# A change to a kernel

A Trainium2 kernel in raw Bass. Each change is traced through the code before it is run; then its result is given, and at the end why.

## The inputs

From the reference program:

~~~python
D_MODEL = 1024
BATCH = 1
SEQ = 256
DEPTH = 2
SSD_HEADS = 16
SSD_HEAD_DIM = 64
D_SSD = SSD_HEADS * SSD_HEAD_DIM
SSD_GROUPS = 2
SSD_STATE = 128
SSD_CONV = 4
SSD_CHUNK = 256
CONV_DIM = D_SSD + 2 * SSD_GROUPS * SSD_STATE
ATT_HEADS = 8
ATT_HEAD_DIM = 128
D_ATT = ATT_HEADS * ATT_HEAD_DIM
IDX_HEADS = 8
IDX_HEAD_DIM = 64
TOPK_MAX = 256
Q_BLOCK = 128
ROPE_THETA = 500000.0
ATT_ROPE_DIM = ATT_HEAD_DIM // 4
IDX_ROPE_DIM = IDX_HEAD_DIM // 4
D_MIX = D_SSD + D_ATT
D_FF = 2816
EPS = 1e-6
MIX_SPLITS = (D_SSD, CONV_DIM, SSD_HEADS, D_ATT, D_ATT, D_ATT,
              IDX_HEADS * IDX_HEAD_DIM, IDX_HEAD_DIM, IDX_HEADS)
SPLIT_POINTS = tuple(int(p) for p in np.cumsum(MIX_SPLITS)[:-1])
D_IN_PROJ = sum(MIX_SPLITS)
GRID_W = 64
CTX_LEN = 256
HEAD_DIM = 64
CONV_W = 512
CONV_K = 31
NA_HEADS = 8
NA_W = NA_HEADS * HEAD_DIM
NA_KH_MAX = 8
NA_KW = 16
NA_QCW = 16
NA_KCW = 32
NA_NCB = GRID_W // NA_QCW
GQA_Q_HEADS = 8
GQA_KV_HEADS = 2
N_BRANCH = 3
NEG = -1e30
def setup_inputs(seed=0):
    out = dict(first_inputs(seed))
    for name, value in second_inputs(seed + 1).items():
        if name != "x":
            out[name + "_2"] = value
    return out
def setup_inputs(seed=0):
    import zlib
    import numpy as np
    out = dict(_drawn_inputs(seed))
    spreads = {}
    factors = {'ssd_norm': 2.9,
     'norm_ffn2': 4.273,
     'final_norm': 2.768,
     'b_mod_2': 4.257,
     'norm1_g_2': 6.229,
     'norm2_g_2': 2.67,
     'conv_b_2': 8.0,
     'conv_ln_g_2': 6.093,
     'conv_ln_b_2': 8.0,
     'na_rpb_2': 8.0,
     'q_norm_g_2': 8.0,
     'k_norm_g_2': 8.0}
    for name, (base, spread) in spreads.items():
        noise = np.random.default_rng([zlib.crc32(name.encode()), seed]).standard_normal(out[name].shape)
        drawn = base * np.exp(spread * noise) if base else spread * noise
        out[name] = jnp.asarray(drawn.astype(out[name].dtype))
    for name, factor in factors.items():
        out[name] = (out[name] * factor).astype(out[name].dtype)
    return out
~~~

## The kernel

This version passes the check below. Parts that the changes do not touch are left out, as marked.

~~~python
from contextlib import ExitStack
import concourse.bass as bass
from concourse import mybir
F32 = mybir.dt.float32
F32R = mybir.dt.float32r
I32 = mybir.dt.int32
ALU = mybir.AluOpType
ACT = mybir.ActivationFunctionType
AX = mybir.AxisListType
P = 128
D = 1024
T = 256
# ... lines 13 to 19 left out
SSD_H, SSD_P = 16, 64
# ... lines 21 to 73 left out
        fills = out.setdefault(slot, [])
# ... lines 75 to 128 left out
    for fills in FILLS.values():
# ... lines 130 to 149 left out
PAIRS = SSD_H // 2
# ... lines 151 to 236 left out
        self.name, self.i, self.layer, self.end = name, i, layer, end
        self.slot, self.use, self.before = slot, use, before
# ... lines 239 to 246 left out
def plan_pieces():
    out, held, uses, mixed, mixed1 = [], {}, [0] * NW, 0, 0
    up_held, released = {}, list(range(-NW, 0))
    def add(name, i, layer, end, slot):
# ... lines 251 to 253 left out
    for l in range(DEPTH):
        second, turned = None, False
        for n, (name, i, end) in enumerate(LAYER1):
# ... lines 257 to 268 left out
            add(name, i, l, ("third", end[1] + l * 2 * THIRDS) if isinstance(end, tuple) else end + l * ITEMS1, slot)
# ... lines 270 to 292 left out
    for layer in range(DEPTH):
        pieces, item_end = layer2_pieces(item, layer)
        split, base = 0, (len(out) - begun) % NW
        for n, (name, i, end) in enumerate(pieces):
            if n >= MIX2_PIECES:
                add(name, i, layer, end, order[(len(out) - begun) % NW])
                continue
            add(name, i, layer, end, order[(base + n % MIX2_SLOTS) % NW])
# ... lines 301 to 320 left out
def program(nc, g, out):
    with ExitStack() as ctx:
        address = {}
        def sb(name, cols, dt=F32):
            address[name] = -(-nc.sbuf_base // 32) * 32
            return ctx.enter_context(nc.sbuf_tensor(name, [P, cols], dt))
        def sem(name):
            return ctx.enter_context(nc.semaphore(name))
        ring = sb("ring", NW * SLOT)
        xT = sb("xT", 2 * KD * T)[:, :].rearrange("p (h c t) -> p h c t", h=2, c=KD)
        hT_flat = sb("hT", 2 * KD * T)
        hT = hT_flat[:, :].rearrange("p (h c t) -> p h c t", h=2, c=KD)
        sq_flat = sb("sq", 2 * KD * T)
        sq = sq_flat[:, :].rearrange("p (h c t) -> p h c t", h=2, c=KD)
        R = sb("R", 12288)
        Q = sb("Q", 6144)
        G = sb("G", 3584)
        A2 = sb("A2", 2048)
        gkT = sb("gkT", 512)
        bias_na = sb("bias_na", 2 * T)[:, :].rearrange("p (b j) -> p b j", b=2)
        params = sb("params", PARAM_TILES * P)
        modraw = sb("modraw", DEPTH * 96)
        ident = sb("ident", P)
        ones = sb("ones", P)
        tri = sb("tri", 2 * T)[:, :].rearrange("p (s l) -> p s l", s=2)
        caus = sb("caus", 2 * T)[:, :].rearrange("p (s l) -> p s l", s=2)
        namask = sb("namask", T)
        gain_qk = sb("gain_qk", DEPTH * 2 * HD)[:, :].rearrange("p (l k d) -> p l k d", l=DEPTH, k=2)
        rows16 = sb("rows16", 6 * SSD_H)
# ... lines 350 to 355 stand in the diff
            return G[:, 0:KD * T].rearrange("p (h c t) -> p h c t", h=1, c=KD)
        sq_sum = G[:, KD * T:KD * T + 2 * T]
        slots = [ring[:, i * SLOT:(i + 1) * SLOT] for i in range(NW)]
        def over(name, place, start, cols):
            return nc.alloc_sbuf_tensor_at(name, [P, cols], F32R, offset=address[place] + 4 * start)[:, :]
        uppers = [over("upper0", "Q", 0, SLOT), over("upper1", "sq", 0, SLOT), over("upper2", "sq", SLOT, SLOT)]
        uppers1 = uppers + [over("upper3", "R", 7216, SLOT), over("upper4", "R", 9264, SLOT), over("upper5", "R", 0, SLOT)]
        whole = (address["A2"] - address["sq"]) // 4
        over_uppers = nc.alloc_sbuf_tensor_at("over_uppers", [P, whole], F32R, offset=address["sq"])
        over_ring = nc.alloc_sbuf_tensor_at("over_ring", [P, NW * SLOT], F32R, offset=address["ring"])
        col = {name: (address[name] - address["sq"]) // 4 for name in ("sq", "R", "Q", "G")}
        UPPER_HALVES = [(col["Q"], col["Q"] + 1024), (col["sq"], col["sq"] + 1024), (col["sq"] + 2048, col["sq"] + 3072),
                        (col["R"] + 7216, col["R"] + 8240), (col["R"] + 9264, col["R"] + 10288), (col["R"], col["R"] + 1024),
                        (col["R"] + 5168, col["R"] + 9264), (col["R"] + 10288, col["G"])]
        def two_at(span, cols, a, b, n=PC):
            return bass.AP(span, a, [[cols, P], [b - a, 2], [1, n]])
        def parts1(piece):
            if piece.name not in ("qidx", "qkv"):
                w = piece.width
                return uppers1[piece.up][:, 0:w], lowers[piece.slot][:, 0:w], slots[piece.slot][:, 0:w]
            at = piece.slot * SLOT
            return (two_at(over_uppers, whole, *UPPER_HALVES[piece.up], SLOT // 2),
                    two_at(over_ring, NW * SLOT, at, at + SLOT // 2, SLOT // 2),
                    slots[piece.slot].rearrange("p (a n) -> p a n", a=2))
        lowers = [over(f"lower{i}", "ring", i * SLOT, SLOT) for i in range(NW)]
        h_pair = over("h_pair", "hT", 0, 2 * KD * T).rearrange("p (c e t) -> p c e t", c=KD, e=2)
        h_up, h_low = h_pair[:, :, 0, :], h_pair[:, :, 1, :]
        h_whole = hT_flat[:, :].rearrange("p (c e t) -> p c e t", c=KD, e=2)[:, :, 1, :]
        hid_pair = over("hid_pair", "R", 0, 2 * KF * T).rearrange("p (c e t) -> p c e t", c=KF, e=2)
        hid_up, hid_low = hid_pair[:, :, 0, :], hid_pair[:, :, 1, :]
        hid_whole = R[:, 0:2 * KF * T].rearrange("p (c e t) -> p c e t", c=KF, e=2)[:, :, 1, :]
        XP = 260
        xraw = R[:, 0:KC1 * XP].rearrange("p (c t) -> p c t", c=KC1)
        assert address["bias_na"] == address["gkT"] + 4 * 512
        mod_rows = [R[:, 2048:3072], nc.alloc_sbuf_tensor_at("mod_rows1", [P, 1024], F32, offset=address["gkT"])[:, :]]
        xconv = R[:, 3120:3120 + KC1 * T].rearrange("p (c t) -> p c t", c=KC1)
        xtok = R[:, 6192:6192 + 2 * D].rearrange("p (s n) -> p s n", s=2)
        cbm = R[:, 8240:8240 + 1024].rearrange("p (g s l) -> p g s l", g=2, s=2)
        IW = 648
        idxt = R[:, 9264:9264 + 2 * IW].rearrange("p (s n) -> p s n", s=2)
        qiT = R[:, 10560:10560 + 1024].rearrange("p (c t) -> p c t", c=4)
        kiT = R[:, 11584:11584 + T]
        qkv = Q[:, :].rearrange("p (s n) -> p s n", s=2)
        qT = sq_flat[:, 0:2048].rearrange("p (h t) -> p h t", h=ATT_H)
        kT = sq_flat[:, 2048:4096].rearrange("p (h t) -> p h t", h=ATT_H)
        zT = xT[:, 1]
        ysT = R[:, 0:2048].rearrange("p (c t) -> p c t", c=KD)
        ys_pair = over("ys_pair", "hT", 0, 2 * KD * T).rearrange("p (c e t) -> p c e t", c=KD, e=2)
        ya_pair = over("ya_pair", "R", 3120, 2 * KD * T).rearrange("p (c e t) -> p c e t", c=KD, e=2)
        relu_buf = G[:, 0:1024].rearrange("p (b n) -> p b n", b=2)
        score = [G[:, 1024:1152], G[:, 1152:1408]]
# ... lines 407 to 413 stand in the diff
        def sm(i):
            return (A2[:, 0:512], A2[:, 512:1024], G[:, 2048:2560])[i % 3]
        def sm2(j, e):
            i = 2 * (j % 2) + e
            return A2[:, 512 * i:512 * (i + 1)]
        pT2 = [v.rearrange("p s l -> p (s l)") for v in (caus, tri)]
        pT = [A2[:, 1024 + 512 * i:1024 + 512 * (i + 1)] for i in range(2)]
        glu = [A2[:, 512 * i:512 * (i + 1)] for i in range(3)]
        naqT, nakT = [Q[:, 2048 * i:2048 * (i + 1)].rearrange("p (c t) -> p c t", c=4) for i in range(2)]
        nav = Q[:, 4096:6144].rearrange("p (s n) -> p s n", s=4)
        gate = R[:, 0:4096].rearrange("p (c t) -> p c t", c=KD)
        y2 = R[:, 4096:8192].rearrange("p (c t) -> p c t", c=KD)
        cin_pitch = 2 * (HALO + T) + 2 * HALO + 2
        cin = R[:, 4096:4096 + KC2 * cin_pitch].rearrange("p (c t) -> p c t", c=KC2)
        cout = R[:, 8192:10240].rearrange("p (c t) -> p c t", c=KC2)
        lnsq = R[:, 4096:6144].rearrange("p (c t) -> p c t", c=KC2)
        lroot = R[:, 6400:6912]
        naoT = G[:, 0:2048].rearrange("p (c t) -> p c t", c=KC2)
        goT = Q[:, 0:2048].rearrange("p (c t) -> p c t", c=KC2)
        h2_whole = [v.rearrange("p (c t) -> p c t", c=KD) for v in (sq_flat[:, 0:2048], R[:, 10240:12288])]
        h2_up = over("h2_up", "hT", 0, 2 * KD * T).rearrange("p (h c t) -> p h c t", h=2, c=KD)
        half_apart = (address["R"] - address["sq"]) // 4 + 10240
# ... lines 436 to 439 left out
        def chunks_over(name, place, start, c=KC2):
            return over(name, place, start, c * 2 * T).rearrange("p (c t) -> p c t", c=c)
        y2_up, y2_low = chunks_over("y2_up", "hT", 0, KD), chunks_over("y2_low", "R", 4096, KD)
        uppers2 = lowers
        branch_low = [chunks_over("cout_low", "R", 8192), chunks_over("na_low", "G", 0), chunks_over("g_low", "Q", 0)]
        cout_up = [over(f"cout_up{c}", place, start, 2 * T)
                   for c, (place, start) in enumerate((("G", 2048), ("G", 3072), ("R", 7168), ("R", 7680)))]
# ... lines 447 to 453 left out
        h2_early = G[:, 0:KD * T].rearrange("p (c t) -> p c t", c=KD)
        gqT = sq_flat[:, 2048:4096].rearrange("p (c t) -> p c t", c=4)
        gtok = G[:, 0:2560].rearrange("p (s n) -> p s n", s=4)
        gvtok = G[:, 2560:3072].rearrange("p (s n) -> p s n", s=4)
# ... lines 458 to 494 left out
        M = psum[4:8]
# ... lines 496 to 503 left out
        landed = [sem(f"weights_landed{i}") for i in range(NW)]
        gemm_filled = sem("gemm_filled")
        pair_free = [sem("pair_free0"), sem("pair_free1")]
        ident_landed, consts_landed = sem("ident_landed"), sem("consts_landed")
        params_landed, gains_landed = sem("params_landed"), sem("gains_landed")
        pos_float, small_filled, params_ready = sem("pos_float"), sem("small_filled"), sem("params_ready")
        trig_ready, angles_ready = sem("trig_ready"), sem("angles_ready")
        cc_ready, cc_zeroed = sem("cc_ready"), sem("cc_zeroed")
        x_landed, ctx_landed = sem("x_landed"), sem("ctx_landed")
        stage_free = sem("stage_free")
        x_turned, x_ready, ctx_ready = sem("x_turned"), sem("x_ready"), sem("ctx_ready")
        sq_ready, ssq_filled, root_ready = sem("sq_ready"), sem("ssq_filled"), sem("root_ready")
        h_ready, h_scaled = sem("h_ready"), sem("h_scaled")
        up_ready, low_ready, third_used = sem("up_ready"), sem("low_ready"), sem("third_used")
        h_whole_ready, h_up_ready, hid_up_ready = sem("h_whole_ready"), sem("h_up_ready"), sem("hid_up_ready")
        glu_ready, hid_ready = sem("glu_ready"), sem("hid_ready")
        silu_ready, hid_whole_ready = sem("silu_ready"), sem("hid_whole_ready")
        x_half, first_bank = sem("x_half"), sem("first_bank")
        sq_sum_step, r_ready, gate_scaled, glu_scaled = (sem(n) for n in (
            "sq_sum_step", "r_ready", "gate_scaled", "glu_scaled"))
        dve_done, pool_done = sem("dve_done"), sem("pool_done")
        pad_ready, conv_ready, xconv_ready = sem("pad_ready"), sem("conv_ready"), sem("xconv_ready")
# ... lines 526 to 531 stand in the diff
            "mix_r_ready", "r_col_filled", "r_col_ready", "first_tap", "z_ready"))
        ys_whole_ready, ys_up_ready, ya_up_ready = (sem(n) for n in ("ys_whole_ready", "ys_up_ready", "ya_up_ready"))
        xtok_filled, xtok_ready = sem("xtok_filled"), sem("xtok_ready")
        cb_filled, cb_ready = sem("cb_filled"), sem("cb_ready")
        csrow_filled, seg_ready, decay_ready, mt_ready = (sem(n) for n in (
            "csrow_filled", "seg_ready", "decay_ready", "mt_ready"))
        y_filled, y_evicted, y_gated = sem("y_filled"), sem("y_evicted"), sem("y_gated")
        ysq_ready, yssq_filled, yroot_ready, ys_ready = (sem(n) for n in (
            "ysq_ready", "yssq_filled", "yroot_ready", "ys_ready"))
        roped_idx, roped_qk = sem("roped_idx"), sem("roped_qk")
        idxT_filled, idxT_ready, qkT_filled, qkT_ready = (sem(n) for n in (
            "idxT_filled", "idxT_ready", "qkT_filled", "qkT_ready"))
        logit_filled, relu_ready, score_step = sem("logit_filled"), sem("relu_ready"), sem("score_step")
        s_filled, s_masked, nmx_ready, exp_ready, p_ready, s_free = (sem(n) for n in (
            "s_filled", "s_masked", "nmx_ready", "exp_ready", "p_ready", "s_free"))
        pT_filled, pT_ready, o_filled, o_ready = (sem(n) for n in ("pT_filled", "pT_ready", "o_filled", "o_ready"))
        rp_landed, rp_zero, rp_stored, bias_ready = (sem(n) for n in ("rp_landed", "rp_zero", "rp_stored", "bias_ready"))
        bias_landed = [sem("bias_landed0"), sem("bias_landed1")]
        gsq_ready, gss_ready, groot_ready, g_normed, roped_g = (sem(n) for n in (
            "gsq_ready", "gss_ready", "groot_ready", "g_normed", "roped_g"))
        gT_filled, gT_ready, kv_ready = sem("gT_filled"), sem("gT_ready"), sem("kv_ready")
        cin_pad, cout_ready = sem("cin_pad"), sem("cout_ready")
# ... lines 554 to 559 left out
        x_root = G[:, 2048:2304]
# ... lines 561 to 636 left out
        def split1_low(eng, pos):
# ... lines 638 to 640 left out
            eng.tensor_tensor(low, weight, up.bitcast(F32), ALU.subtract).then_inc(low1_ready, 1)
        def split2_low(eng, pos):
            piece = PIECES[pos]
            eng.wait_ge(up2_ready, piece.n + 1)
            eng.tensor_tensor(lowers[piece.slot], slots[piece.slot], uppers2[piece.up].bitcast(F32), ALU.subtract)\
# ... lines 646 to 675 left out
        for l in range(DEPTH):
            for i, name, place, start in ((0, "norm_ffn1", "hT", 0), (1, "norm_ffn2", "Q", 2048)):
                h_here = over(f"h_pair{2 * l + i}", place, start, 2 * KD * T).rearrange("p (c e t) -> p c e t", c=KD, e=2)
# ... lines 679 to 695 left out
        def _(sp):
# ... lines 697 to 749 left out
                if at == 2:
                    const_dmas()
                src, k, cols = source(piece.name, piece.i, piece.layer)
                if piece.before is not None:
                    ended(sp, piece.before)
                dst = slots[piece.slot][:, 0:k * cols].rearrange("p (k n) -> p k n", k=k)
                if piece.name == "glu":
                    for e in range(2):
                        sp.dma_start(dst[:, :, 128 * e:128 * (e + 1)], src[:, :, e, :]).then_inc(landed[piece.slot], 16)
                    continue
                if piece.name == "dk":
                    for first, at, n in ((0, COL_DT, DK_KW), (DK_KW, COL_KI, N_KW)):
                        sp.dma_start(dst[:, :, first:first + n], src[:, :, at:at + n]).then_inc(landed[piece.slot], 16)
                    continue
                if piece.name == "branch_c":
                    for e in range(2):
                        sp.dma_start(dst[HD * e:HD * (e + 1)], src[e]).then_inc(landed[piece.slot], 16)
                    continue
                sp.dma_start(dst, src).then_inc(landed[piece.slot], 16)
            for s in range(2):
                sp.wait_ge(out_ready, s + 1)
                sp.dma_start(out_rows[:, s, 0:512], stage[:, s, 0:512]).then_inc(stored, 16)
            sp.wait_ge(stored, 64)
        @block.gpsimd
        def _(pool):
            pool.memset(csT, 0.0).then_inc(csT_zeroed, 1)
            pool.memset(rp_pad[0:120, :, :], 0.0).then_inc(rp_zero, 1)
            pool.wait_ge(rp_zero, 1)
            pool.dma_start(rp_raw[0:120],
                           g["na_rpb_2"].rearrange("l h r c -> (l h r) c").rearrange("(s p) c -> p s c", p=120))\
                .then_inc(rp_landed, 16)
            pool.wait_ge(rp_landed, 16)
            pool.tensor_copy(rp_pad[0:120, :, 48:48 + RPB_C], backwards(rp_raw[0:120])).then_inc(rp_zero, 1)
            pool.wait_ge(rp_zero, 2)
            pool.dma_start(rpb_scratch.rearrange("(s p) c -> p s c", p=120), rp_pad[0:120, :, :])\
                .then_inc(rp_stored, 16)
            pool.wait_ge(rp_stored, 16)
            def add_squares(n, m):
                for i in range(1, 4):
                    pool.wait_ge(sq_ready, 4 * n + i + 1)
                    if i > 1:
                        pool.wait_ge(sq_sum_step, 3 * m + i - 1)
                    pool.tensor_tensor(sq_sum, G[:, 0:2 * T] if i == 1 else sq_sum, G[:, 2 * T * i:2 * T * (i + 1)],
                                       ALU.add).then_inc(sq_sum_step, 1)
            def add_pairs(n, pairs, src, done):
                for i in range(1, pairs):
                    pool.wait_ge(sq_ready, 4 * n + i + 1)
                    if i > 1:
                        pool.wait_ge(pair_sum_step, done + i - 1)
                    pool.tensor_tensor(sq_sum.rearrange("p (c t) -> p c t", c=2), src[:, 0:2, :] if i == 1 else
                                       sq_sum.rearrange("p (c t) -> p c t", c=2), src[:, 2 * i:2 * i + 2, :],
                                       ALU.add).then_inc(pair_sum_step, 1)
# ... lines 802 to 811 left out
            def rotate(x1, x2, cos, sin, tmp, chain, ready):
# ... lines 813 to 816 left out
                chain(pool.tensor_tensor(x1, tmp[0], tmp[1], ALU.subtract))
                return pool.tensor_tensor(x2, tmp[2], tmp[3], ALU.add).then_inc(ready, 1)
# ... lines 819 to 855 left out
            for layer in range(DEPTH):
# ... lines 857 to 895 left out
                for n in range(NA_UNITS):
# ... lines 897 to 900 left out
                    pool.tensor_tensor(bias_na[:, n % 2, :], bias_na[:, n % 2, :], namask[:, :], ALU.add)\
# ... lines 902 to 904 left out
                for b in range(1, 3):
                    for m in range(KD):
# ... lines 907 to 909 left out
                        pool.tensor_tensor(y2[:, m, 0:nT], y2[:, m, 0:nT], gate[:, m, 0:nT], ALU.add)\
# ... lines 911 to 922 left out
        def _(act):
            act.dma_start(ident[:, :], g["c_ident"]).then_inc(ident_landed, 16)
# ... lines 925 to 1018 left out
            def gained(f, i, x_done):
# ... lines 1020 to 1022 left out
                act.activation(G[:, 2 * T * i:2 * T * (i + 1)].rearrange("p (c t) -> p c t", c=2),
                               xT[:, 0, 2 * i:2 * i + 2, :], ACT.Square).then_inc(sq_ready, 1)
            def mix_gained(l, i, x_done):
# ... lines 1026 to 1029 left out
                act.activation(G[:, 2 * T * i:2 * T * (i + 1)].rearrange("p (c t) -> p c t", c=2),
# ... lines 1031 to 1147 left out
            for l in range(DEPTH):
# ... lines 1149 to 1266 left out
                for i in range(PAIRS):
                    act.wait_ge(seg_ready, l * PAIRS + i + 1)
                    act.activation(mt[i % 2], mt[i % 2], ACT.Exp).then_inc(decay_ready, 1)
                    if i == PAIRS - 2:
                        y_squares(0)
                    if i == PAIRS - 1:
                        root_table()
                        y_root(0)
                    for e in range(2):
                        take_fills("head", 2 * i + e)
                        if (i, e) == (PAIRS - 1, 0):
# ... lines 1278 to 1566 left out
        def _(pe):
# ... lines 1568 to 1578 left out
            def turned(x_in):
                for j in range(4):
                    for n in range(4):
                        c, s = 2 * j + n // 2, n % 2
                        mm = pe.transpose(M[j][:, 128 * n:128 * (n + 1)], x_in[:, s, 128 * c:128 * (c + 1)],
                                          ident[:, :])
# ... lines 1585 to 1663 left out
            def ffn(f, h_before, between=None):
                for p in range(FF_IN_PIECES):
                    it = f.item + p
                    bank = start_item(it)
                    if f.n == 0 and p == 3:
                        pe.wait_ge(pos_float, 1)
                        pe.transpose(M[2][:, 0:2], pos_row, ident[0:2, 0:2]).then_inc(small_filled, 1)
# ... lines 1671 to 1692 left out
                    if p == 0 and f.n == 0:
                        pe.wait_ge(params_landed, 16 * len(param_dmas()[1]))
                        for n in range(1, PARAM_TILES):
                            rows_ = min(P, N_PARAM - P * n)
                            mm = pe.transpose(M[1][:, 128 * (n - 1):128 * (n - 1) + rows_], prow[0:rows_, n, :],
                                              ident[0:rows_, 0:rows_])
# ... lines 1699 to 1736 left out
            def out_chunks(it, n, h_before, at, third):
                chunks = {(3, 0): (0, 1), (3, 1): (2, 3, 4, 5), (3, 2): (6, 7)}.get((at, third), ())
                sums = start_item(it) if 0 in chunks else pair[it % 2]
                for c in chunks:
# ... lines 1741 to 1751 left out
                    for s in range(2):
                        mm = pe.transpose(M[2 * s + q][:, off:off + 128], hT[:, 0, c, 128 * s:128 * (s + 1)], ident[:, :])
# ... lines 1754 to 1782 left out
            def attention(u0, n, s_mm, o_mm, after):
                for i in range(n + 3):
# ... lines 1785 to 1789 left out
                    if 2 <= i < n + 2:
# ... lines 1791 to 1794 left out
                        for q in range(UNIT_W // 128):
                            block = slice(128 * q, 128 * (q + 1))
                            mm = pe.transpose(M[2][:, block], sm(j)[:, block], ident[:, :])
# ... lines 1798 to 1804 left out
            def pair_attention(u0, masked, o0, pairs, s_mm, o_mm, after, steps):
                for i in range(steps):
# ... lines 1807 to 1817 left out
                    if i % 2 == 0:
                        if j >= 2:
                            pe.wait_ge(o_ready, o0 + j - 1)
                        for e in range(2):
                            pe.wait_ge(p_ready, u0 + 2 * (j - 1) + e + 1)
                            for q in range(4):
                                o = 256 * (q % 2) + 128 * (q // 2) if kind.endswith("c") else 128 * q
                                mm = pe.transpose(M[2 + e][:, o:o + 128], sm2(j - 1, e)[:, 128 * q:128 * (q + 1)],
                                                  ident[:, :])
# ... lines 1827 to 1835 left out
            pe.transpose(M[0][:, 0:128], prow[:, 0, :], ident[:, :]).then_inc(small_filled, 1)
            def turn_index(l):
                pe.wait_ge(roped_idx, (l * 4 + 4))
                for n in range(3):
                    for q in range(4 if n < 2 else 2):
                        c, s = 2 * n + q // 2, q % 2
                        mm = pe.transpose(M[n][:, 128 * q:128 * (q + 1)], idxt[:, s, 128 * c:128 * (c + 1)],
                                          ident[:, :])
                    mm.then_inc(idxT_filled, 1)
            for l in range(DEPTH):
# ... lines 1846 to 1851 left out
                for name, count in MIX_ORDER[:-1]:
                    for i in range(count):
                        if name == "dkT":
                            pe.wait_ge(dkT_ready, l + 1)
                            bank = start_item(mix + n)[0]
                            for s in range(2):
                                mm = pe.transpose(bank[:, DK * s:DK * (s + 1)], dkT[:, 128 * s:128 * (s + 1)], ident[:, :])
# ... lines 1859 to 1876 left out
                        else:
# ... lines 1878 to 1881 left out
                            elif n == 1:
                                pe.wait_ge(mix_r_ready, l + 1)
                                for s in range(2):
                                    mm = pe.matmul(M[1][:, s:s + 1], root[:, 128 * s:128 * (s + 1)], ident[:, 0:1],
# ... lines 1886 to 1896 left out
                def fill(kind, i):
                    for what, n in FILLS.get((kind, i), ()):
# ... lines 1899 to 1909 left out
                        else:
# ... lines 1911 to 1914 left out
                            for c in range(8):
                                mm = pe.transpose(bank[c // 4][:, 128 * (c % 4):128 * (c % 4 + 1)],
                                                  mod_rows[n % 2][:, 128 * c:128 * (c + 1)], ident[:, :])
# ... lines 1918 to 1937 left out
                for n in range(4):
# ... lines 1939 to 1941 left out
                    for c in range(4):
                        mm = pe.transpose(M[(n + 1) % 4][:, 128 * c:128 * (c + 1)],
                                          xconv[:, 4 * q + c, 128 * s:128 * (s + 1)], ident[:, :])
                    mm.then_inc(xtok_filled, 1)
                pe.wait_ge(xtok_ready, (l * 4 + 2))
                for e in range(2):
                    o = T * e
                    pe.matmul(M[2][0:PAIRS, o:o + T], adt[:, 0, e:SSD_H:2], tri[:, 0, :], start=True, stop=False)
                    mm = pe.matmul(M[2][0:PAIRS, o + 128:o + T], adt[:, 1, e:SSD_H:2], tri[:, 1, 128:T],
# ... lines 1951 to 1953 left out
                for gr in (1, 0):
                    if gr == 0:
                        pe.wait_ge(xtok_ready, (l * 4 + 4))
                    for s in range(2):
                        mm = pe.matmul(M[gr][:, T * s:T * (s + 1)], xconv[:, 8 + gr, 128 * s:128 * (s + 1)],
                                       xconv[:, 10 + gr, :], start=True, stop=True)
                    mm.then_inc(cb_filled, 1)
                def y_sums(gr):
                    pe.wait_ge(ysq_ready, l * 2 + gr + 1)
                    for c in range(4):
                        mm = pe.matmul(yssq[gr], ones[:, :], zT[:, 4 * gr + c, :], start=c == 0, stop=c == 3)
                    mm.then_inc(yssq_filled, 1)
                def turn_qk(j):
                    if j >= 3:
                        pe.wait_ge(qkT_ready, l * 8 + j - (2 if j < 6 else 1))
                    for q in range(4):
                        c, s = 2 * j + q // 2, q % 2
                        mm = pe.transpose(qk_bank(j)[:, 128 * q:128 * (q + 1)], qkv[:, s, 128 * c:128 * (c + 1)],
                                          ident[:, :])
                    mm.then_inc(qkT_filled, 1)
                for i in range(PAIRS + 1):
                    if i < PAIRS:
# ... lines 1976 to 1986 stand in the diff
                        fill("head", 2 * i)
                    if i >= 1:
                        c = i - 1
                        pe.wait_ge(mt_ready, l * PAIRS + c + 1)
                        if c >= 2:
                            pe.wait_ge(y_evicted, l * PAIRS + c - 1)
                        bank = M[2 + c % 2]
                        for s in range(2):
                            for e in range(2):
                                r = SSD_P * e
                                mm = pe.matmul(bank[r:r + SSD_P, 128 * s:T], xtok[:, s, 128 * c + r:128 * c + r + SSD_P],
                                               mt[c % 2][:, e, T * s:T * s + T - 128 * s], start=s == 0, stop=s == 1)
                        mm.then_inc(y_filled, 1)
                    if i < PAIRS:
                        fill("head", 2 * i + 1)
                pe.wait_ge(roped_qk, l * 2 + 2)
                pe.wait_ge(seg_ready, l * PAIRS + PAIRS)
                for j in range(5):
                    if j == 2:
                        pe.wait_ge(y_evicted, l * PAIRS + PAIRS)
                    turn_qk(j)
                y_sums(1)
# ... lines 2009 to 2042 left out
            for layer in range(DEPTH):
# ... lines 2044 to 2093 left out
                for j in range(5):
                    if j == 4:
                        pe.wait_ge(gT_ready, 5 * layer + 1)
                    for s in range(2 * nh if j < 4 else 4):
                        mm = pe.transpose(M[j % 4][:, 128 * s:128 * (s + 1)], gtok[:, s, 128 * j:128 * (j + 1)],
                                          ident[:, :])
# ... lines 2100 to 2162 left out
        def _(dve):
# ... lines 2164 to 2177 left out
            def angles():
                dve.wait_ge(small_filled, 3)
                dve.tensor_copy(pos_col, M[2][:, 0:2]).then_inc(params_ready, 1)
                dve.wait_ge(params_ready, 3)
                for s in range(2):
                    start(dve.tensor_scalar(angle[:, 0, s, :], freq_row, pos_col[:, s:s + 1], None, ALU.mult))
                start.settle()
                for k, quarter in ((1, 0.0), (3, 0.25)):
                    start(dve.tensor_scalar(angle[:, k], angle[:, 0], 1 / TWO_PI, quarter, ALU.mult, ALU.add))
                start.settle()
                for k in (1, 3):
                    start(dve.tensor_scalar(angle[:, k], angle[:, k], ROUND, None, ALU.add))
                start.settle()
                for k in (1, 3):
                    start(dve.tensor_scalar(angle[:, k], angle[:, k], -ROUND, None, ALU.add))
                start.settle()
                for part in (TP1, TP2, TP3):
                    for k in (1, 3):
                        src = angle[:, 0] if part == TP1 else angle[:, k + 1]
                        start(dve.scalar_tensor_tensor(out=angle[:, k + 1], in0=angle[:, k], scalar=-part, in1=src,
                                                       op0=ALU.mult, op1=ALU.add))
                    start.settle()
                start(dve.tensor_scalar(angle[:, 4], angle[:, 4], TWO_PI / 4, None, ALU.add))
                start.settle()
# ... lines 2202 to 2207 stand in the diff
                start.settle()
                assert start.n == DVE_START, start.n
            def mix_gained_low(l, i):
                for c in (2 * i, 2 * i + 1):
                    dve.wait_ge(h1_up_ready, l * KD + c + 1)
                    dve.scalar_tensor_tensor(out=h_low[:, c, :], in0=xT[:, 0, c, :], scalar=pcol("norm_mix", c, l, KD),
                                             in1=h_up[:, c, :].bitcast(F32), op0=ALU.mult, op1=ALU.subtract)\
                       .then_inc(h_ready, 1)
            def context():
                for j in range(4):
                    dve.wait_ge(x_turned, 4 + j + 1)
                    dve.tensor_copy(xT[:, 1, 2 * j:2 * j + 2, :], M[j][:, :].rearrange("p (c t) -> p c t", c=2))\
                       .then_inc(ctx_ready, 1)
            def modulation():
                step = Chain(dve, mod_step)
                b0, _ = PARAMS["b_mod_2"]
                bias = params[:, b0:b0 + 96].rearrange("p (l c) -> p l c", l=DEPTH)
                evicted(dve, (DEPTH - 1) * ITEMS1 + FILL_ITEM["turn", MOD_TURNS - 1])
                for layer in range(DEPTH):
                    step(dve.tensor_tensor(mod[:, layer], mod[:, layer],
                                           bias[:, layer].unsqueeze(2).broadcast_to([P, 48, 2]), ALU.add))
                step.settle()
                for layer in range(DEPTH):
                    step(dve.tensor_scalar(mod[:, layer, 16:24, :], mod[:, layer, 16:24, :], 0.5, None, ALU.mult))
                    for c in (8, 32):
                        step(dve.tensor_scalar(mod[:, layer, c:c + 8, :], mod[:, layer, c:c + 8, :], 1.0, None, ALU.add))
# ... lines 2234 to 2243 left out
            def split_low(f, p):
# ... lines 2245 to 2247 left out
                dve.tensor_tensor(f.lower(p)[:, 0:n], slot[:, 0:n], f.upper(p)[:, 0:n].bitcast(F32), ALU.subtract)\
# ... lines 2249 to 2257 left out
            def gained_low(f, i):
                for c in (2 * i, 2 * i + 1):
                    dve.wait_ge(h_up_ready, (f.n * KD + (c + 1)))
                    dve.scalar_tensor_tensor(out=f.h[:, c, 1, :], in0=xT[:, 0, c, :], scalar=f.gain(c),
                                             in1=f.h[:, c, 0, :].bitcast(F32), op0=ALU.mult, op1=ALU.subtract)\
                       .then_inc(h_ready, 1)
            def hidden_low(f, q):
                dve.wait_ge(hid_up_ready, f.hidden(q))
                dve.tensor_tensor(hid_of(hid_low, q), hid_of(hid_whole, q), hid_of(hid_up, q).bitcast(F32),
                                  ALU.subtract).then_inc(hid_ready, 1)
# ... lines 2268 to 2280 left out
            def whole_part(f, c, shift, half):
                dve.wait_ge(h_gained, (f.n - 2 * DEPTH) * KD + c + 1)
                dve.scalar_tensor_tensor(out=h_whole[:, c, :], in0=root[:, 0:T], scalar=shift(c),
                                         in1=x_gained[half][:, c, :], op0=ALU.mult, op1=ALU.add)\
                   .then_inc(h_whole_ready, 1)
            def low_part(f, c):
                dve.wait_ge(h_up_ready, f.n * KD + c + 1)
                dve.tensor_tensor(h_low[:, c, :], h_whole[:, c, :], h_up[:, c, :].bitcast(F32), ALU.subtract)\
# ... lines 2289 to 2294 left out
            def half_low(layer, half, whole, n, c):
                dve.wait_ge(h2_up_ready, n * KD + c + 1)
                dve.scalar_tensor_tensor(out=h2_low(c, half, 1).rearrange("p a t -> p (a t)"), in0=whole[:, c, :],
                                         scalar=mod[:, layer, c, half:half + 1],
                                         in1=h2_up[:, half, c, :].bitcast(F32), op0=ALU.add, op1=ALU.subtract)\
                   .then_inc(h_ready, 1)
            def ctx_low(c):
                dve.wait_ge(ctx_up_ready, (c - CTX_FREE) % KD + 1)
                dve.scalar_tensor_tensor(out=h2_low(c, 1, 1).rearrange("p a t -> p (a t)"), in0=h2_ctx[:, c, :],
                                         scalar=mod[:, 0, c, 1:2], in1=h2_up[:, 1, c, :].bitcast(F32),
                                         op0=ALU.add, op1=ALU.subtract)
# ... lines 2306 to 2312 left out
            def ffn(f, residual_gain, half=0, out_gain=None, ahead=None):
                for p in range(FF_IN_PIECES):
# ... lines 2315 to 2322 left out
                    for b in range(2):
                        dst = glu[q % 3][:, T * b:T * (b + 1)] if p % 2 == 0 else hid_whole[:, 2 * q + b, :]
                        ins = dve.tensor_reduce(dst, pair[it % 2][b][:, :].rearrange("p (e t) -> p t e", e=2), AX.X,
                                                ALU.add)
# ... lines 2327 to 2345 left out
                for p in range(FF_IN_PIECES, FF_PIECES):
# ... lines 2347 to 2368 left out
                    if third == 2:
                        it = f.item + (FF_IN_PIECES + n)
                        def add_half(b, part):
                            m = 2 * n + b
                            return dve.scalar_tensor_tensor(out=xT[:, half, m, :],
                                                            in0=pair[it % 2][b][:, T * part:T * (part + 1)],
                                                            scalar=residual_gain(m, half), in1=xT[:, half, m, :],
                                                            op0=ALU.mult, op1=ALU.add)
# ... lines 2377 to 2422 left out
            def residual(item, n_items, halves, gain, first=0, by_bank=False, added=None):
                for n in range(n_items):
# ... lines 2425 to 2427 left out
                    for b in range(2):
# ... lines 2429 to 2433 left out
                        for n_, hf in enumerate(halves):
                            ins = dve.scalar_tensor_tensor(out=xT[:, hf, m, :],
                                                           in0=pair[it % 2][b][:, n_ * T:(n_ + 1) * T],
                                                           scalar=gain(m, hf), in1=xT[:, hf, m, :],
                                                           op0=ALU.mult, op1=ALU.add)
# ... lines 2439 to 2441 left out
            def mask_unit(u0, i):
# ... lines 2443 to 2446 left out
                for r, keys in enumerate(UNIT_KEYS):
                    ins = dve.tensor_tensor_reduce(buf[:, keys], M[i % 2][:, keys], selb[:, keys], -ATT_SCALE, 3e38,
                                                   ALU.add, ALU.min, nmx[:, b, r:r + 1])
                ins.then_inc(nmx_ready, 1)
            def mask_pair(u0, j, kind, masked, bias_n):
                for e in range(2):
# ... lines 2453 to 2465 left out
                    dve.tensor_tensor(local_s, local_bank, backwards(bias), ALU.subtract).then_inc(s_masked, 1)
# ... lines 2467 to 2489 left out
            for l in range(DEPTH):
# ... lines 2491 to 2512 left out
                def conv(c0):
                    evicted(dve, mix + c0 // 2)
                    dve.wait_ge(first_tap, l * KC1 + c0 + 2)
                    for k in range(1, TAPS1):
                        if k > 1:
                            chain.settle()
                        for c in range(c0, c0 + 2):
                            src, w = xraw[:, c, k:k + T], pcol("conv_w", KC1 * k + c, l, TAPS1 * KC1)
                            ins = dve.scalar_tensor_tensor(out=xconv[:, c, :], in0=src, scalar=w,
                                                           in1=xconv[:, c, :], op0=ALU.mult, op1=ALU.add)
# ... lines 2523 to 2556 left out
                def turned_mod(kind, i):
                    for what, n in FILLS.get((kind, i), ()):
# ... lines 2559 to 2562 left out
                        for b in range(2):
                            at = l * 96 + 16 * n + 8 * b
                            ins = dve.tensor_reduce(
                                modraw[:, at:at + 8].rearrange("p (c v) -> p c v", v=2),
                                pair[it % 2][b][:, :].rearrange("p (c j v) -> p c v j", c=4, v=MOD_W)[:, :, 0:2, :],
                                AX.X, ALU.add)
# ... lines 2569 to 2572 left out
                chain(dve.tensor_tensor(dtr, dtr, head_rows(dt_bias_r), ALU.add))
# ... lines 2574 to 2577 left out
                chain(dve.scalar_tensor_tensor(out=dt, in0=dtr, scalar=0.0, in1=dte, op0=ALU.max, op1=ALU.add))
# ... lines 2579 to 2584 left out
                        split1_low(dve, mixp + 12)
                    qkv_ahead("z", i)
                all_evicted(dve, mix + BEFORE_QKV)
                chain(dve.tensor_scalar(wi, idxt[:, :, 640:648], 8 ** -0.5, None, ALU.mult))
                chain.settle()
                steps = l * 16
                for u in range(8):
                    s = u // 4
                    dve.wait_ge(relu_ready, (l * 8 + (u + 1)))
                    for e in range(2):
                        h, n = 2 * (u % 4) + e, 2 * u + e
                        if h:
                            dve.wait_ge(score_step, (steps + n))
                        dve.scalar_tensor_tensor(out=score[s], in0=relu_buf[:, u % 2, T * e:T * e + KEYS[s]],
                                                 scalar=wi[:, s, h:h + 1],
                                                 in1=score[s] if h else caus[:, s, 0:KEYS[s]], op0=ALU.mult,
                                                 op1=ALU.add).then_inc(score_step, 1)
                    qkv_ahead("logit", u)
                turned_mod("logit", 7)
                dve.wait_ge(score_step, (steps + 16))
                dve.wait_ge(cs_filled, (l + 1))
                dve.tensor_copy(cs, M[0][:, 0:32].rearrange("p (s h) -> p s h", s=2)).then_inc(cs_ready, 1)
# ... lines 2607 to 2613 stand in the diff
                       .then_inc(cb_ready, 1)
                dve.wait_ge(cs_ready, (l + 1))
                dve.wait_ge(cb_ready, (l * 2 + 2))
                done = l * PAIRS
                def gate_y(c):
                    dve.wait_ge(y_evicted, done + c + 1)
                    dve.wait_ge(z_ready, 4 * l + c // 2 + 1)
                    dve.tensor_tensor(ysT[:, c, :], ysT[:, c, :], zT[:, c, :], ALU.mult).then_inc(y_gated, 1)
                def top_round():
                    for s in range(2):
                        chain(dve.max(top8[:, s, :], score[s]))
                    chain.settle()
                    for s in range(2):
                        chain(dve.match_replace(score[s], top8[:, s, :], score[s], TAKEN))
                    chain.settle()
                def y_factor(gr):
                    half = root[:, T * gr:T * (gr + 1)]
                    dve.wait_ge(yroot_ready, l * 2 + gr + 1)
                    chain(dve.reciprocal(half, half))
                def y_normed(gr):
                    half = root[:, T * gr:T * (gr + 1)]
                    chain.settle()
# ... lines 2636 to 2640 left out
                def y_low(gr):
                    dve.wait_ge(ys_up_ready, 2 * l + gr + 1)
                    c = slice(4 * gr, 4 * gr + 4)
                    dve.tensor_tensor(ys_pair[:, c, 1, :], ysT[:, c, :], ys_pair[:, c, 0, :].bitcast(F32),
                                      ALU.subtract).then_inc(ys_ready, 1)
                for i in range(PAIRS + 2):
                    if 1 <= i < PAIRS + 1:
# ... lines 2648 to 2658 left out
                    if i < PAIRS:
# ... lines 2660 to 2664 left out
                        for e in range(2):
                            h, half, row = 2 * i + e, mt[i % 2][:, e, :], M[(i + 1) % 2][:, T * e:T * (e + 1)]
                            dve.tensor_scalar(half[:, 0:T], row, cs[:, 0, h:h + 1], 0.0, ALU.subtract, ALU.min)
                            ins = dve.tensor_scalar(half[:, T:384], row[:, 128:T], cs[:, 1, h:h + 1], 0.0,
                                                    ALU.subtract, ALU.min)
                        ins.then_inc(seg_ready, 1)
                    if i == PAIRS:
                        y_factor(0)
                        y_normed(0)
                    if i >= 2:
                        c = i - 2
                        dve.wait_ge(y_filled, done + c + 1)
                        dve.scalar_tensor_tensor(out=ysT[:, c, :], in0=xconv[:, c, :],
                                                 scalar=dcol[:, l * KD + c:l * KD + c + 1], in1=M[2 + c % 2][:, 0:T],
                                                 op0=ALU.mult, op1=ALU.add).then_inc(y_evicted, 1)
# ... lines 2680 to 2684 left out
                    if i == PAIRS:
                        chain(dve.tensor_scalar(selb, G[:, 1024:1024 + UNIT_W], TAKEN / 2, NEG, ALU.is_gt, ALU.mult))
# ... lines 2687 to 2691 left out
                        for e in range(2):
                            turned_mod("head", 2 * (PAIRS - 1) + e)
                gate_y(PAIRS - 1)
# ... lines 2695 to 2698 left out
                for i in range(ATT_H + 4):
                    if i >= 4:
                        dve.wait_ge(ya_up_ready, u0 + i - 3)
                        dve.tensor_tensor(ya_pair[:, i - 4, 1, :], M[3][:, 0:T], ya_pair[:, i - 4, 0, :].bitcast(F32),
                                          ALU.subtract).then_inc(o_ready, 1)
# ... lines 2704 to 2740 left out
            for layer in range(DEPTH):
# ... lines 2742 to 2770 left out
                def tap(c, k):
# ... lines 2772 to 2776 left out
                    if k == 0:
                        ins = dve.tensor_scalar(dst, src, w, pcol("conv_b_2", KC2 * layer + c), ALU.mult, ALU.add)
                    else:
                        ins = dve.scalar_tensor_tensor(out=dst, in0=src, scalar=w, in1=dst, op0=ALU.mult, op1=ALU.add)
# ... lines 2781 to 2792 left out
                def g_sums(s):
                    h0 = 8 if last and s >= 2 else 0
                    dve.wait_ge(gsq_ready, 4 * layer + s + 1)
                    dve.tensor_reduce(gss[:, s, h0:10],
                                      gsq[:, s % 3, HD * h0:640].rearrange("p (h d) -> p h d", d=HD), AX.X, ALU.add)\
# ... lines 2798 to 2840 left out
                def gated_branch(b, n):
# ... lines 2842 to 2845 left out
                    for k in range(2):
                        m = 2 * n + k
                        ins = dve.scalar_tensor_tensor(out=(gate if b else y2)[:, m, 0:nT], in0=gate[:, m, 0:nT],
                                                       scalar=1.0, in1=pair[it % 2][k][:, 0:nT], op0=ALU.add,
# ... lines 2850 to 2852 left out
                def branch_low_part(b, c):
                    low, src = branch_low[b][:, c, 0:nT], (cout, naoT, goT)[b][:, c, 0:nT]
                    dve.wait_ge(branch_up_ready, branch_step(layer, b, c))
                    dve.tensor_tensor(low, src, branch_up(layer, b, c).bitcast(F32), ALU.subtract).then_inc(branch_split, 1)
# ... lines 2857 to 2862 left out
                for i in range(max(WEAVES[layer]) + 2):
# ... lines 2864 to 2886 left out
                    elif what == "mean":
                        evicted(dve, item + WOVEN_ITEMS[layer]["mean", 0, 0])
                        for c in range(KC2):
                            ins = dve.tensor_tensor(cout[:, c, 0:nT], cout[:, c, 0:nT], lroot[:, 0:nT], ALU.subtract)
# ... lines 2891 to 2912 left out
                def y2_low_part(m):
                    dve.wait_ge(y2_up_ready, KD * layer + m + 1)
                    dve.tensor_tensor(y2_low[:, m, 0:nT], y2[:, m, 0:nT], y2_up[:, m, 0:nT].bitcast(F32),
                                      ALU.subtract).then_inc(y2_split, 1)
# ... lines 2917 to 3007 left out
~~~

## The check

Each version is built for the chip and then run in the instruction-level simulator with its race detector on. The run must end, and the outputs must be finite and agree with the reference within bounds. A version can fail by a data race, a semaphore race, a deadlock, NaN or inf, wrong values, a read of memory that it has not written, or a refusal by the build. The simulator fills memory that was never written with NaN and refuses most reads of bytes that still belong to an earlier tile. The race detector takes semaphore waits and drains, with what follows from them, as order. Queue order serves between TensorE's matmuls and transposes, except in the row-tile case below; on another engine it does not order a compute instruction's write after an earlier compute instruction's read, whatever the distance. It also counts as data races, when nothing orders them, two engines on one PSUM bank and 32-partition quadrant, reads included; two matmuls from different row tiles of one tiling mode into one bank and quadrant; and two Pool instructions in which different Q7 cores both read or both write the same 16 partitions, the cores being counted from each operand's start partition. A wait on an engine's compute instruction covers its earlier compute instructions. Most reads of SBUF or PSUM bytes last written under another tensor's name are refused, padding included.

## Change 1, to the kernel above

~~~diff
--- before.py
+++ after.py
@@ -350,6 +350,7 @@
         trig1 = sb("trig1", 4 * 16)
         trig2 = sb("trig2", 4 * 32)
         small = sb("small", 586)
+        pick = sb("pick", PAIRS, F32R)
         def squares_of(nh):
             if nh == 2:
                 return sq
@@ -407,7 +408,8 @@
         selb = G[:, 1536:1536 + UNIT_W]
         rope1 = G[:, 2048:3072].rearrange("p (i h f) -> p i h f", i=4, h=16)
         mt = [A2[:, 768 * i:768 * (i + 1)].rearrange("p (e n) -> p e n", e=2) for i in range(2)]
-        csT = G[:, 3072:3584]
+        csT = over("csT", "G", 3072, 512)
+        LOW_ROW = 32
         dkT = A2[:, 0:T]
         def qk_bank(j):
             return (M[0], M[1], M[3], M[0], M[1], M[3], M[1], M[3])[j]
@@ -526,6 +528,7 @@
         dt_pos, dt_exp, dt_ln, adt_ready = (sem(n) for n in ("dt_pos", "dt_exp", "dt_ln", "adt_ready"))
         cs_filled, cs_ready = sem("cs_filled"), sem("cs_ready")
         csT_zeroed, csT_filled, csT_ready = sem("csT_zeroed"), sem("csT_filled"), sem("csT_ready")
+        csT_up_ready, pick_ready = sem("csT_up_ready"), sem("pick_ready")
         dkT_ready = sem("dkT_ready")
         up1_ready, low1_ready, h1_up_ready = (sem(n) for n in ("up1_ready", "low1_ready", "h1_up_ready"))
         mix_r_ready, r_col_filled, r_col_ready, first_tap, z_ready = (sem(n) for n in (
@@ -1976,11 +1979,12 @@
                         if i == 0:
                             pe.wait_ge(cs_ready, l + 1)
                             pe.wait_ge(csT_ready, l + 1)
+                            pe.wait_ge(pick_ready, 1)
                         if i < 2:
                             pe.wait_ge(cb_ready, l * 2 + i + 1)
                         if i >= 2:
                             pe.wait_ge(seg_ready, l * PAIRS + i - 1)
-                        pe.matmul(M[(i + 1) % 2][:, :], ident[:, i:i + 1].to_broadcast([P, P]), csT,
+                        pe.matmul(M[(i + 1) % 2][:, :], pick[:, i:i + 1].to_broadcast([P, P]), csT,
                                   start=True, stop=True).then_inc(csrow_filled, 1)
                         if i == PAIRS - 1:
                             y_sums(0)
@@ -2202,6 +2206,8 @@
                 for k in (2, 4):
                     dve.tensor_scalar(angle[:, k], angle[:, k], 3.1415925, -3.1415925, ALU.min, ALU.max)\
                        .then_inc(angles_ready, 1)
+                dve.tensor_tensor(pick[:, :], ident[:, 0:PAIRS], ident[:, LOW_ROW:LOW_ROW + PAIRS], ALU.add)\
+                   .then_inc(pick_ready, 1)
                 for e in range(2):
                     r = slice(SSD_P * e, SSD_P * (e + 1))
                     start(dve.tensor_copy(dcol[r, :], dskip_r[r, e:32:2]))
@@ -2607,7 +2613,10 @@
                 dve.wait_ge(csT_filled, l + 1)
                 if l == 0:
                     dve.wait_ge(csT_zeroed, 1)
-                dve.tensor_copy(csT[0:PAIRS, :], M[2][0:PAIRS, :]).then_inc(csT_ready, 1)
+                dve.tensor_copy(csT[0:PAIRS, :], M[2][0:PAIRS, :]).then_inc(csT_up_ready, 1)
+                dve.wait_ge(csT_up_ready, l + 1)
+                dve.tensor_tensor(csT[LOW_ROW:LOW_ROW + PAIRS, :], M[2][0:PAIRS, :], csT[0:PAIRS, :].bitcast(F32),
+                                  ALU.subtract).then_inc(csT_ready, 1)
                 for n, gr in enumerate((1, 0)):
                     dve.wait_ge(cb_filled, (l * 2 + (n + 1)))
                     dve.tensor_tensor(cbm[:, gr], M[gr][:, :].rearrange("p (s t) -> p s t", s=2), tri, ALU.mult)\
~~~

### Trace

1. The diff, hunk by hunk.
 - `pick = sb("pick", PAIRS, F32R)`: a new SBUF tensor, 8 columns, 32 bytes per partition, allocated after `small`.
 - `csT` changes from a slice of `G` to `over("csT", "G", 3072, 512)`, the same bytes under the name csT with dtype F32R; `LOW_ROW = 32`.
 - New semaphores `csT_up_ready` and `pick_ready`.
 - PE: one added wait on `pick_ready`; the stationary operand becomes `pick[:, i:i+1]` in place of `ident[:, i:i+1]`.
 - DVE start-up: a `tensor_tensor` adds two column ranges of `ident` into `pick`.
 - DVE per layer: the `csT` copy now increments `csT_up_ready`; a wait and a subtraction into rows 32..39 follow, and the subtraction increments `csT_ready`.

2. Placement. `over` is defined above its new use and returns `[:, :]`, so `csT` remains an access pattern of [128, 512]. `G` has 3584 columns and 3072 + 512 = 3584, so the tensor ends where `G` ends. `pick` comes after `bias_na` and `gkT`, so `assert address["bias_na"] == address["gkT"] + 4 * 512` is unmoved. The growth is 32 bytes plus alignment, and no total can be formed from the printed lines.

3. The arithmetic of `pick`. Column i is `ident[:, i] + ident[:, 32 + i]`. For i = 0 it has ones at rows 0 and 32; for i = 3 at rows 3 and 35; for i = 7 at rows 7 and 39. No column has a 2, since 0..7 and 32..39 are disjoint. The matmul computes lhsT.T @ rhs, so every output row of bank `M[(i + 1) % 2]` gets csT[i] + csT[32 + i]. Row i holds the value rounded to F32R and row 32 + i the remainder, itself rounded to F32R. The weights are exact ones, so the sum restores the value nearly to fp32. That matches the up/low splitting elsewhere, as in `split1_low`. The consumer subtracts `cs` and clamps with `ALU.min` at 0, so a last-bit error is harmless.

4. Does `pick` read `ident` before it has landed? `ident` comes by a DMA on the ACT queue. The new instruction stands after the angle code, in the function whose first line is `dve.wait_ge(small_filled, 3)`. The increments of `small_filled` come from PE transposes, such as `pe.transpose(M[2][:, 0:2], pos_row, ident[0:2, 0:2]).then_inc(small_filled, 1)`, which take `ident` as an operand. PE's own wait on `ident_landed` is among the left-out lines, but those transposes already need it. DVE therefore follows the landing through PE. Both inputs are in SBUF and start at partition 0, so they share a quadrant and the hang condition of the Trainium skill's VectorE: DVE Perf Modes page does not arise.

5. Does the added instruction upset the `start` counter? It is not wrapped in `start(...)`, so `assert start.n == DVE_START, start.n` sees the same count. Its neighbours write `angle` and `dcol`, not `pick` or `ident`. It increments `pick_ready` to 1.

6. PE's wait on `pick_ready`. At i = 0 of layers 0 and 1 PE waits for 1; the value becomes 1 during start-up and has one incrementer. Can it deadlock? Within `angles()` the DVE instruction waits on another engine only through `small_filled` 3, given by PE in its start-up and first ffn, ahead of the layer's head loop. No cycle appears. `pick` is never rewritten, so no WAR hazard exists.

7. Who writes each byte of `csT` under that name? `pool.memset(csT, 0.0).then_inc(csT_zeroed, 1)` covers all 128 partitions and 512 columns, now as csT in F32R. The copy writes rows 0..7 and the subtraction rows 32..39. The matmul reads all 128 rows: 8 + 8 from DVE, 112 zeros from the memset.
 Does anything write `G[:, 3072:3584]` between the memset and layer 1's last read? Printed first-phase users are squares in 0:2048, `sq_sum` 2048:2560, `relu_buf` and `score` below 1408, `selb` from 1536, `rope1` 2048:3072, `sm` 2048:2560, and the upper half at G 0:1024. All end by 3072. `cout_up[1]` over G 3072 belongs to the later layer loop, after the last csT read. Placements of some staging buffers are left out and stay a residual risk.

8. Is the memset in F32R accepted? Value 0.0 is exact in any rounding. The Trainium skill does not say whether a GpSimd memset takes float32r, so this is a remaining uncertainty and not a shown fault. The F32R tag on the name makes all 128 rows come from F32R writers, and both matmul operands are F32R.

9. The DVE chain in layer l. `dve.wait_ge(csT_filled, l + 1)` orders PE's cumulative sums in `M[2]` before the copy. For l = 0 `csT_zeroed` is waited on before either write. The copy increments `csT_up_ready` to l + 1 (1, then 2), and `dve.wait_ge(csT_up_ready, l + 1)` stands before the subtraction. The same-engine read of `csT[0:PAIRS]` is thus ordered by a semaphore, which the DVE page requires since its DRAIN does not make such a read safe.

10. Operands of the subtraction. in0 is `M[2][0:8]`, 512 fp32 columns; in1 is `csT[0:8]` seen as F32; the output is `csT[32:40]`. One input is in PSUM and one in SBUF, within the limit of one PSUM tensor input. The hang needs two SBUF inputs, so it does not apply. The output starts in quadrant 1 while the inputs start in quadrant 0; that page's model treats a changed output quadrant as holding the instruction, not as an error. Eight partitions from 32 stay in one quadrant. Output and input rows do not overlap.

11. PSUM `M[2]` is now read for longer. Can PE write it meanwhile? After the sums PE issues `cb` matmuls into M[1] and M[0]. Head rows go to M[1] and M[0] behind `csT_ready`. The first later writer of M[2] printed is the y matmul with c = 0, `bank = M[2 + c % 2]`, behind `mt_ready`; that derives from `seg_ready`, issued by DVE after the subtraction and incremented by an instruction whose wait covers earlier ones. `qk_bank` never gives M[2]. The bank is safe.

12. PE reads and reuse. PE waits `csT_ready` l + 1, now incremented by the subtraction, once per layer, so the values are 1 and 2 as before. It covers the earlier copy too. For layer 1, both DVE writes follow `csT_filled` 2, which PE increments after layer 0's eight row matmuls; WAR on rows 0..7 and 32..39 is ordered. The first such matmul at l = 0, i = 0 writes M[1] after `cb_ready` 1, the middle one i = 4 writes M[1] after `seg_ready` 3, and i = 7 writes M[0] after `seg_ready` 6; these gates are unchanged.

13. The stationary operand has step 0 over 128 columns, as it had in `ident`, now in F32R. The output is one bank, 512 fp32, which fits the bank limit. The Trainium skill does not say that a broadcast stationary is barred for float32r.

14. Weighing. No printed line shows a race, a hang, a bad value or a foreign-name read. The riskiest new access is the subtraction's read of `csT[0:PAIRS]` right after its write, closed by `dve.wait_ge(csT_up_ready, l + 1)`; next is the full-height csT read, closed by the memset under the csT name. What remains is the F32R memset and unseen users of the last 512 columns of `G`. A pass is forecast.

Verdict before the run: it passes the check (chance of passing: 83 in 100).

### Result

The version was refused by the build.

~~~text
AssertionError: memset: ap has dtype dt.float32r, which MEMSET cannot write (the compiler back end fails NEFF generation with NCC_IXCG864, an ISA check); memset a float32 bitcast of the access pattern instead, ap.bitcast(dt.float32), which fills it with the constant's float32 bits (a float32r matmul truncates the low 12 mantissa bits of whatever the tile holds)
  line 3015, in kernel: program(nc, args, out)
  line 776, in program: @block.gpsimd
  line 778, in _: pool.memset(csT, 0.0).then_inc(csT_zeroed, 1)
~~~

## Trying a fix

The message refuses `pool.memset(csT, 0.0).then_inc(csT_zeroed, 1)`, line 778 of the built program: the destination has dtype float32r, which MEMSET cannot write. That line is not in the diff. The change set it off through `csT = over("csT", "G", 3072, 512)`, because `over` allocates with F32R, while the former slice of `G` was F32. Step 8 named the memset's dtype as an uncertainty without calling it a fault. A repair can let the memset write 32-bit zeros as float32 while `csT` stays F32R for the matmul. A bitcast at the memset does this under the same tensor name. Clearing through a slice of `G` would leave the untouched rows under another name, and making `csT` F32 would lose the change's purpose.

~~~diff
--- before.py
+++ after.py
@@ -776,5 +776,5 @@
         @block.gpsimd
         def _(pool):
-            pool.memset(csT, 0.0).then_inc(csT_zeroed, 1)
+            pool.memset(csT.bitcast(F32), 0.0).then_inc(csT_zeroed, 1)
             pool.memset(rp_pad[0:120, :, :], 0.0).then_inc(rp_zero, 1)
             pool.wait_ge(rp_zero, 1)
~~~

The build should accept the float32 view that its message proposes. The bytes, the tensor name, the semaphore and its count stay as they were, and zero has no low mantissa bits to lose. The later F32R writes and the broadcast of `pick` have not yet been built, so a second refusal may be hidden there. The allocation of `pick` precedes the failing line and evidently fits. A pass is likely. Chance of passing: 84 in 100.

The patched version passed the check.

The pass bears out the cause and the forecast: the float32 view builds, and neither the F32R writes nor the broadcast of `pick` hid a second refusal. It does not show behaviour on hardware, since the patched version was not run on a chip. The patch cures the fault. It adds no order and gives up no overlap and no part of the change; no other printed memset names an operand shown to be float32r.

## Why change 1 failed

MEMSET cannot write a float32r destination; the build's message gives this rule and supplies the float32 bitcast as the remedy. Before the change the same line was legal, because `csT` was a slice of `G`, which `sb` allocates as F32 by default. The cure is real for the check: zeros still fill the 112 rows outside 0..7 and 32..39, and `csT_zeroed` still comes before the DVE writes.

On a chip. The build refuses this version, so no program exists and nothing reaches a chip.

The trace in hindsight. Step 8 went wrong. It reached the exact line and asked "Is the memset in F32R accepted?", then left the matter as "a remaining uncertainty and not a shown fault". Its remark that 0.0 is exact in any rounding concerns the value and does not answer whether the operand is legal. Its sentence that the tag "makes all 128 rows come from F32R writers" counted the cause of the refusal as a merit.

Step 7 had already counted the memset as a valid writer, and step 14 named it as what closes the full-height read of `csT` before listing the doubt and forecasting a pass. The printed code shows the change of dtype, but the MEMSET rule first appears in the message, so the code alone could not settle the question. The trace named no second fault, and the patched version showed none.

To carry over. When a change retypes a buffer to float32r for a matmul, check every existing instruction that writes that name, unchanged lines included. MEMSET is refused on a float32r access pattern, and a float32 bitcast of the same tensor is the form that the message gives and that passed here.
